# A change to a kernel

A Trainium2 kernel in raw Bass for eight cores. Each change is traced through the code before it is run; then its result is given, and at the end why.

## The inputs

From the reference program:

~~~python
D_MODEL = 1024
BATCH = 1
SEQ = 1024
DEPTH = 1
CHUNK = 64
N_META = 16
N_HEADS = 8
HEAD_DIM = 64
V_HEAD_DIM = 2 * HEAD_DIM
QK_COLS = N_HEADS * 2 * HEAD_DIM
ATTN_WIDTH = N_HEADS * V_HEAD_DIM
ROPE_DIMS = HEAD_DIM // 4
ROPE_THETA = 500000.0
Q_BLOCK = 128
NEG_INF = -1e30
CONV_WIDTH = D_MODEL
CONV_K = 31
SPLIT_IDX = [QK_COLS, 2 * QK_COLS, 2 * QK_COLS + ATTN_WIDTH,
             2 * QK_COLS + ATTN_WIDTH + 2 * CONV_WIDTH]
IN_COLS = 2 * QK_COLS + ATTN_WIDTH + 2 * CONV_WIDTH + 2 * D_MODEL
PEER_HEADS = 8
PEER_KEYS = 128
PEER_N = PEER_KEYS * PEER_KEYS
PEER_DKEY = 256
PEER_TOPK = 16
PEER_TOKEN_BLOCK = 128
LN_EPS = 1e-5
DEEPNORM_ALPHA = (2 * DEPTH) ** 0.25
DEEPNORM_BETA = (8 * DEPTH) ** -0.25
kernel_name = "hybrid_diffattn_conformer_peer_block"
~~~

The reference program's inputs, by name, type and shape, before any split over the cores:

~~~text
x: float32 [1, 1024, 1024]
meta: float32 [16, 1024]
ln_in_g: float32 [1024]
ln_in_b: float32 [1024]
w_in: float32 [1, 1024, 7168]
b_in: float32 [1, 7168]
lambda_q1: float32 [1, 64]
lambda_k1: float32 [1, 64]
lambda_q2: float32 [1, 64]
lambda_k2: float32 [1, 64]
subln_g: float32 [1, 128]
w_attn_proj: float32 [1, 1024, 1024]
dw_kernel: float32 [1, 31, 1024]
dw_bias: float32 [1, 1024]
conv_ln_g: float32 [1, 1024]
conv_ln_b: float32 [1, 1024]
w_conv_proj: float32 [1, 1024, 1024]
b_conv_proj: float32 [1, 1024]
w_out: float32 [1, 1024, 1024]
b_out: float32 [1, 1024]
ln1_g: float32 [1, 1024]
ln1_b: float32 [1, 1024]
peer_wq: float32 [1, 1024, 2048]
peer_subkeys: float32 [1, 8, 2, 128, 128]
peer_u: float32 [1, 16384, 1024]
peer_v: float32 [1, 16384, 1024]
ln2_g: float32 [1, 1024]
ln2_b: float32 [1, 1024]
~~~

## The kernel

This version passes the check below. Parts that the changes do not touch are left out, as marked.

~~~python
import math
import concourse.bass as bass
from concourse import mybir
F32 = mybir.dt.float32
F32R = mybir.dt.float32r
U32 = mybir.dt.uint32
ACT = mybir.ActivationFunctionType
ALU = mybir.AluOpType
AX = mybir.AxisListType
CORES = 8
P = 128
D = 1024
KD = D // P
T = 1024
M = 16
L = T + M
# ... lines 17 to 20 left out
TAPS = 31
PAD = TAPS - 1
K = 16
KEYS = 128
HALF = 4
TILES = T // P + 1
BANK = 512
# ... lines 28 to 33 left out
OWN = PAD
META = PAD + T
COLS = PAD + L
C_QKV = 0
C_GLU = C_QKV + 12
C_QKV2 = C_GLU + 16
C_FILL = C_QKV2 + 12
# ... lines 41 to 80 left out
class Chain:
    def __init__(self, eng, sem):
        self.eng, self.sem, self.n = eng, sem, 0
    def mark(self, ins):
        ins.then_inc(self.sem, 1)
        self.n += 1
        return self.n
    def then(self, ins):
        self.eng.wait_ge(self.sem, self.mark(ins))
def row(ap, n=P):
    return ap.rearrange("(o d) -> o d", o=1).to_broadcast([n, ap.shape[0]])
def tile_cols(t):
    if t == TILES - 1:
        return META, M
    return OWN + t * P, P
def encoder_block(nc, A, out):
    def sem(name):
        return nc.alloc_semaphore(name=name)
    base = 16512
    def place(name, shape, at, dt=F32):
        return nc.alloc_sbuf_tensor_at(name, shape, dt, offset=base + at)
    KB = 1024
    identity = place("identity", [P, P], 0)
# ... lines 104 to 106 left out
    KT = X + 2 * HT
    VA = KT + HALF * L * 4
# ... lines 109 to 111 left out
    v_sb = place("v_sb", [P, TILES, BANK], VA)
    W = VA + TILES * BANK * 4
    h_own = place("h_own", [P, D], W)
    UP = W + 4 * KB
    u_pad = place("u_pad", [P, KD, PAD + P], UP)
    YC = UP + KD * (PAD + P) * 4
    y_conv = place("y_conv", [P, KD, P], YC)
    MK = YC + 4 * KB
    kmask = place("kmask", [P, L], MK, F32R)
    PR = MK + L * 4
    prob = place("prob", [P, 2, L], PR)
    slot_at = [512 + 4 * KB * j for j in range(16)] + [TAIL + 4 * KB, TAIL + 8 * KB, VA, VA + 4 * KB, VA + 14 * KB, PR + 4 * KB]
    raw_slot = [place(f"raw{j}", [P, D], x) for j, x in enumerate(slot_at)]
    part_slot = [place(f"part{j}", [P, D], x, F32R) for j, x in enumerate(slot_at)]
    ring = Ring()
    WT = PR + 2 * L * 4
    wT = place("wT", [P, TILES, P], WT)
    QT = WT + TILES * P * 4
# ... lines 130 to 136 stand in the diff
    k_tok = place("k_tok", [P, 2, BANK], PR)
    rot = place("rot", [P, 4, 8, ROT], PR + 4 * KB)
    glu_t = place("glu_t", [P, 2, PAD + P], YC)
    glu_a = place("glu_a", [P, 2, PAD + P], YC + 1280)
    glu_parts = place("glu_parts", [P, 2, PAD + P], YC + 2560)
    prod = [place("prod0", [P, 4, P], PR + 5 * KB), place("prod1", [P, 4, P], QT + 4 * KB)]
    mask_raw = place("mask_raw", [P, L], QT + 2 * KB)
    qk_bias = place("qk_bias", [P, D], WT)
    def beside(name, r):
        return place(name, [P, BANK], (X + r * COLS * 4 + 640 + 31) // 32 * 32)
# ... lines 147 to 150 left out
    oT_hi = place("oT_hi", [P, 4, P], VA + 8 * KB, F32R)
    oT_lo = place("oT_lo", [P, 4, P], VA + 10 * KB, F32R)
    oT_late = place("oT_late", [P, 4, P], VA + 12 * KB)
    y_tok = place("y_tok", [P, D], UP)
    z = place("z", [P, KD, P], YC)
    o_sq = place("o_sq", [P, 2, HALF, P], YC)
    ln1_g, ln1_b, out_bias = ([beside(f"{x}{f}", 2 * i + f) for f in range(2)]
                              for i, x in enumerate(("ln1_g", "ln1_b", "out_bias")))
    merged = place("merged", [P, D], KT)
# ... lines 160 to 162 left out
    res = place("res", [P, D], KT + 12 * KB)
# ... lines 164 to 166 left out
    h1 = place("h1", [P, D], TAIL)
# ... lines 168 to 175 left out
    ln2_g = place("ln2_g", [P, D], X)
    ln2_b = place("ln2_b", [P, D], X + 4 * KB)
    final = place("final", [P, D], X + 8 * KB)
    sub = place("sub", [P, 2 * HEADS, KEYS], MK)
    q_tok = place("q_tok", [P, 2, BANK], G + 8 * KB)
# ... lines 181 to 207 left out
    hmask = small("hmask", [P, PAD])
# ... lines 209 to 217 left out
    mv = small("mv", [P, 2, 2])
# ... lines 219 to 223 left out
    iota = small("iota", [P, KEYS])
    eps = small("eps", [P, 1])
    ln_sum = small("ln_sum", [P, 2, 3])
# ... lines 227 to 236 stand in the diff
    halved, mask_made, lam_sum, lam_exp = sem("halved"), sem("mask_made"), sem("lam_sum"), sem("lam_exp")
    glu_copied, glu_sum, glu_ev, u_done, u_masked = sem("glu_copied"), sem("glu_sum"), sem("glu_ev"), sem("u_done"), sem("u_masked")
    tap_done, conv_done = sem("tap_done"), sem("conv_done")
    pj, qk_ev, qk_rope, tk, tk_ev, v_ev = (sem(x) for x in ("pj", "qk_ev", "qk_rope", "tk", "tk_ev", "v_ev"))
    at_s, at_mx, at_ex, at_rr, at_mix = (sem("at_" + x) for x in ("s", "mx", "ex", "rr", "mix"))
    at_rest = sem("at_rest")
    at_tr, at_wt, at_o, at_oev = (sem("at_" + x) for x in ("tr", "wt", "o", "oev"))
    y_tr, y_ev, y_var, y_std, y_hat = (sem("y_" + x) for x in ("tr", "ev", "var", "std", "hat"))
    z_tr, z_s, z_hi, z_lo = (sem("z_" + x) for x in ("tr", "s", "hi", "lo"))
    tgb_in, cdb_in, ga_ev, ga_th = (sem(x) for x in ("tgb_in", "cdb_in", "ga_ev", "ga_th"))
    o_small, o_var, o_std, o_norm = (sem("o_" + x) for x in ("small", "var", "std", "norm"))
    o_biased = sem("o_biased")
    o_tr, o_hi, o_lo = (sem("o_" + x) for x in ("tr", "hi", "lo"))
    m_done, m_tr, m_hi, m_lo, m_late = (sem("m_" + x) for x in ("done", "tr", "hi", "lo", "late"))
    o_late = sem("o_late")
    ln1_in, r_var, r_std, h1_done = (sem(x) for x in ("ln1_in", "r_var", "r_std", "h1_done"))
    h_tr, h_hi, h_lo, h_all = (sem("h_" + x) for x in ("tr", "hi", "lo", "all"))
    sub_in = sem("sub_in")
    qy_ev, qy_tr, qy_tev, qy_s, qy_sev = (sem("qy_" + x) for x in ("ev", "tr", "tev", "s", "sev"))
    cv_found, cv_exp, picked, p_tr, p_ev = (sem(x) for x in ("cv_found", "cv_exp", "picked", "p_tr", "p_ev"))
    ge, g_mm, g_ev = (sem(x) for x in ("ge", "g_mm", "g_ev"))
    hot_dve, hot_act, hot_bare = (sem(x) for x in ("hot_dve", "hot_act", "hot_bare"))
    vt, cf_done, ch, cl = sem("vt"), sem("cf_done"), sem("ch"), sem("cl")
    ln2_in, f_first, f_var, f_std = (sem(x) for x in ("ln2_in", "f_first", "f_var", "f_std"))
    f_done, f_out = sem("f_done"), sem("f_out")
    ATTN_ORDER = (2, 3, 0, 1, 6, 7, 4, 5)
    OUT_ORDER = (0, 1, 4, 5, 2, 3, 6, 7)
    def chunk_source(i):
        if C_ATTN <= i < C_OUT:
# ... lines 266 to 271 stand in the diff
    def hi(i):
        return part_slot[ring.hi[i]][:, :]
    def lo(i):
# ... lines 275 to 278 left out
    S = [five[:, 0:L], five[:, 5 * BANK - L:5 * BANK]]
    REST = L - 2 * BANK
    KEY_RUNS = [[(0, BANK), (BANK, BANK), (2 * BANK, REST)], [(REST, BANK), (REST + BANK, BANK), (0, REST)]]
# ... lines 282 to 284 left out
    FILL = 7
    def fill_bank(g):
        return FILL if g < len(FILL_GROUPS) - 1 else 4
# ... lines 288 to 293 stand in the diff
        return [(0, PAD, 0), (PAD, M, META)]
    def ln_bank(f):
        return 6 + f
# ... lines 297 to 302 left out
    def taps_until(u):
        return 4 * u if u <= TILES else 4 * TILES + 5 * (u - TILES)
    def qkv_first(half):
# ... lines 306 to 328 stand in the diff
                    sp.wait_ge(at_o, HEADS)
# ... lines 330 to 337 stand in the diff
            for f in range(2):
                w = slice(f * BANK, f * BANK + BANK)
                sp.wait_ge(f_done, f + 1)
                sp.dma_start(out[:, w], final[:, w]).then_inc(f_out, 16)
            sp.wait_ge(f_out, 32)
        @block.gpsimd
# ... lines 344 to 357 stand in the diff
                             (lamv[:, 0, :], row(A["lambda_q1"])), (lamv[:, 1, :], row(A["lambda_k1"])),
                             (lamv[:, 2, :], row(A["lambda_q2"])), (lamv[:, 3, :], row(A["lambda_k2"])),
                             (sub_g[:, 0:1], A["subln_col"]), (iota[:, :], A["iota"])):
                pool.dma_start(dst, src).then_inc(param_in, 16)
            pool.wait_ge(at_o, HALF)
            pool.dma_start(qk_bias[:, :], row(A["qk_bias"][1])).then_inc(qkb_in, 16)
            pool.wait_ge(used, C_FILL)
            def bias_rows(dst, name, halves, count):
                for g, half_row in zip(halves, dst):
                    pool.dma_start(half_row[:, :], row(A[name][g * BANK:g * BANK + BANK])).then_inc(count, 16)
            bias_rows(tg, "gate_bias", range(4), tgb_in)
            for dst, name, count in ((cd, "b_conv_proj", cdb_in), (v_bias, "v_bias", vb_in), (out_bias, "b_out", ln1_in),
                                     (ln1_g, "ln1_g", ln1_in), (ln1_b, "ln1_b", ln1_in)):
                bias_rows(dst, name, range(2), count)
            pool.wait_ge(used, C_OUT + 6)
            pool.dma_start(sub[:, :, :], A["subkeys"]).then_inc(sub_in, 16)
        @block.tensor
        def _(pe):
            def three(dst, w_hi, w_lo, x_hi, x_lo, first, last):
                nc.tensor.matmul(dst, w_hi, x_hi, start=first, stop=False)
                nc.tensor.matmul(dst, w_hi, x_lo, start=False, stop=False)
                return nc.tensor.matmul(dst, w_lo, x_hi, start=False, stop=last)
            def project(dst, x_hi, x_lo, first_chunk, quarters=range(4), halves=None):
                for q in quarters:
# ... lines 382 to 385 left out
                    for e in range(2):
                        k = 2 * q + e
                        w = slice(e * BANK, e * BANK + BANK)
                        ins = three(dst, x_hi[:, k, :], x_lo[:, k, :], hi(c)[:, w], lo(c)[:, w], k == 0, k == KD - 1)
                    ins.then_inc(used, 1)
            def whole(dst, xs, c, first, last):
                pe.wait_ge(raw_in[ring.raw[c]], ring.landed[c])
                for e in range(2):
                    ins = nc.tensor.matmul(dst, xs[e], raw(c)[:, e * BANK:e * BANK + BANK], start=first and e == 0,
                                           stop=last and e == 1)
                ins.then_inc(used, 1)
            def turn_half(src, f, banks, done, count):
                pe.wait_ge(done, f + 1)
                for k in range(4):
                    ins = nc.tensor.transpose(PS[:, banks[f], k * P:k * P + P],
                                              src[:, (4 * f + k) * P:(4 * f + k + 1) * P], identity[:, :])
                ins.then_inc(count, 1)
            def turn(src, banks, count):
                for f in range(2):
                    for k in range(4):
                        ins = nc.tensor.transpose(PS[:, banks[f], k * P:k * P + P],
                                                  src[:, (4 * f + k) * P:(4 * f + k + 1) * P], identity[:, :])
                    ins.then_inc(count, 1)
            def turn_ln(j):
                n = LN_ROWS[j]
                src = h_own[:, :] if j == 0 else xn[:, j % 2, :]
                pe.wait_ge(ln_xn, j + 1)
                if j:
                    pe.wait_ge(ln_lo, 2 * j)
                for f in range(2):
                    for k in range(4):
# ... lines 417 to 423 stand in the diff
                    pe.wait_ge(glu_copied, x)
                c = C_GLU + x
                pe.wait_ge(lo_made, ring.made[c])
# ... lines 427 to 436 left out
            def branch_piece(x):
# ... lines 438 to 441 left out
                elif g and q == 0:
# ... lines 443 to 445 left out
                project(PS[:, fill_bank(g), :], zT_hi if conv else own_hi, zT_lo if conv else own_lo, C_FILL + 4 * g,
                        [q])
            def qkv_unit(half, u):
# ... lines 449 to 461 stand in the diff
                        k = 2 * q + e
                        w = slice(e * BANK, e * BANK + BANK)
                        ins = three(PS[0:n, bank, :], hT_hi[:, k, c0:c0 + n], hT_lo[:, k, c0:c0 + n],
                                    hi(c)[:, w], lo(c)[:, w], k == 0, k == KD - 1)
                    if one:
                        ins.then_inc(used, 1)
                if not one:
                    ins.then_inc(pj, 1)
            def turn_qk(half, u):
# ... lines 471 to 474 left out
                for h in range(HALF):
                    ins = nc.tensor.transpose(PS[:, 4 + u % 2, h * P:h * P + n], k_tok[0:n, u % 2, h * P:h * P + P],
                                              identity[0:n, 0:n])
# ... lines 478 to 500 left out
            def turn_weights(half, h, runs):
# ... lines 502 to 506 left out
                for b in runs:
# ... lines 508 to 510 left out
                    for j in range(j0, j0 + count):
                        n = P if j < TILES - 1 else M
                        bank, at = W_AT[j]
                        ins = nc.tensor.transpose(PS[0:n, bank, at:at + P], prob[:, 1, j * P:j * P + n],
                                                  identity[:, :])
                    ins.then_inc(at_tr, 1)
            def sum_values(half, h):
                g = half * HALF + h
                for j in range(TILES):
                    if j == 0:
                        pe.wait_ge(at_wt, 3 * g + 2)
                    elif j == W_RUNS[2][0]:
                        pe.wait_ge(at_wt, 3 * g + 3)
                    n = P if j < TILES - 1 else M
                    ins = nc.tensor.matmul(PS[:, 6, 0:P], wT[0:n, j, :], v_sb[0:n, j, h * P:h * P + P],
                                           start=(j == 0), stop=(j == TILES - 1))
# ... lines 527 to 542 stand in the diff
                        pe.wait_ge(at_oev, HALF)
                        pe.wait_ge(glu_copied, 2 * KD)
                        turn(y_conv[:, :, :].rearrange("p k t -> p (k t)"), (6, 7), y_tr)
# ... lines 546 to 549 left out
                if half == 0:
                    pe.wait_ge(ln_lo, 2 * TILES)
# ... lines 552 to 577 left out
            for f in range(2):
# ... lines 579 to 581 left out
                for k in range(HALF):
                    ins = nc.tensor.transpose(PS[:, 6 + f, k * P:k * P + P], o_all[:, f * HALF + k, :], identity[:, :])
                ins.then_inc(o_tr, 1)
            def early(dst, x_hi, x_lo, first_chunk, first, last):
                for e in range(2):
                    c = first_chunk + e
                    pe.wait_ge(lo_made, ring.made[c])
                    for y in range(2):
                        k, w = 2 * e + y, slice(y * BANK, y * BANK + BANK)
                        ins = three(dst, x_hi[:, k, :], x_lo[:, k, :], hi(c)[:, w], lo(c)[:, w], first and k == 0,
                                    last and k == 3)
                    ins.then_inc(used, 1)
            def late(dst, x, first_chunk, first, last):
                for e in range(2):
                    whole(dst, [x[:, 2 * e + y, :] for y in range(2)], first_chunk + e, first and e == 0, last and e == 1)
# ... lines 597 to 613 left out
            def turn_query(g):
# ... lines 615 to 617 left out
                for j in range(4):
                    ins = nc.tensor.transpose(PS[:, 2 + g % 2, j * P:j * P + P], q_tok[:, g % 2, j * P:j * P + P],
                                              identity[:, :])
# ... lines 621 to 646 left out
            def turn_act(b):
# ... lines 648 to 652 left out
                for j in range(4):
                    ins = nc.tensor.transpose(PS[:, 2 + b % 2, j * P:j * P + P],
                                              act_tab[:, (4 * b + j) * P:(4 * b + j + 1) * P], identity[:, :])
                ins.then_inc(vt, 1)
            pe.wait_ge(h_all, 1)
            for i in range(C_V - C_U):
# ... lines 659 to 668 left out
                elif i == 1:
                    score_query(3)
                elif i == PICKS:
                    pe.wait_ge(picked, 1)
                    for j in range(3):
                        ins = nc.tensor.transpose(PS[:, 2, j * P:j * P + P],
                                                  pick[:, j, :, :].rearrange("p h k -> p (h k)"), identity[:, :])
                    ins.then_inc(p_tr, 1)
                elif i >= COEFS and i - COEFS in (0, 2):
# ... lines 678 to 680 left out
            def second(i, f):
# ... lines 682 to 684 left out
                w = slice(f * BANK, f * BANK + BANK)
# ... lines 686 to 700 left out
        def _(act):
            made = 0
            def high(upto):
                nonlocal made
                for i in range(made, min(upto, CHUNKS)):
                    if i in WHOLE:
                        continue
                    act.wait_ge(raw_in[ring.raw[i]], ring.landed[i])
                    if ring.parts_before[i] is not None:
                        act.wait_ge(used, ring.parts_before[i] + 1)
                    nc.scalar.activation(hi(i), raw(i), ACT.Copy).then_inc(hi_made, 1)
                made = max(made, min(upto, CHUNKS))
# ... lines 713 to 725 stand in the diff
                act.wait_ge(ln_var, j + 1)
                n, u = LN_ROWS[j], j % 2
                nc.scalar.activation(std[0:n, u, 1:2], std[0:n, u, 0:1], ACT.Sqrt).then_inc(ln_std, 1)
            def high_ln(j):
                for f in range(2):
                    act.wait_ge(ln_tr, 2 * j + f + 1)
                    for r0, n, c0 in ln_cols(j):
                        ins = nc.scalar.activation(hT_hi[:, 4 * f:4 * f + 4, c0:c0 + n],
                                                   half_tiles(ln_bank(f), f)[:, :, r0:r0 + n], ACT.Copy)
                    ins.then_inc(ln_hi, 1)
            def high_turned(dst, banks, turned, count, scale=1.0, halves=range(2)):
                for f in halves:
                    act.wait_ge(turned, f + 1)
                    nc.scalar.activation(dst[:, 4 * f:4 * f + 4, :], half_tiles(banks[f], f), ACT.Copy,
# ... lines 740 to 745 left out
            def tap_products(upto):
                nonlocal taken
                for x in range(taken, min(upto, 2 * TAPS)):
# ... lines 749 to 753 left out
                    for y in range(4):
                        j = 4 * q + y
                        src = u_pad[:, j, k:k + P]
                        if k == 0:
                            ins = nc.scalar.activation(y_conv[:, j, :], src, ACT.Identity, bias=chan[:, 2, j:j + 1],
                                                       scale=taps[:, j, 0:1])
                        else:
                            ins = nc.scalar.activation(prod[q][:, y, :], src, ACT.Copy, scale=taps[:, j, k:k + 1])
# ... lines 762 to 764 left out
            high(1)
            high_ln(0)
            high(2)
            root(1)
            high(4)
            act.wait_ge(eps_set, 1)
            ln_moments(2)
            def qk_copy(half, u):
# ... lines 773 to 779 stand in the diff
            def v_copy(half, u):
                t = unit_tile(u)
                _, n = tile_cols(t)
                qkv_done(act, half, u)
                nc.scalar.activation(v_sb[0:n, t, :], PS[0:n, u % 4, :], ACT.Copy).then_inc(v_ev, 1)
            def exp_map(half, h, m):
# ... lines 786 to 793 left out
                nc.scalar.activation(prob[:, m, :], S[m], ACT.Exp, bias=negmax[:, m:m + 1],
                                     accum_out=sums[:, g % 2, m:m + 1]).then_inc(at_ex, 1)
            def weights_copy(g, runs):
                for b in runs:
# ... lines 798 to 803 left out
                    if b == 2:
                        bank, at = W_AT[TILES - 1]
                        ins = nc.scalar.activation(wT[0:M, TILES - 1, :], PS[0:M, bank, at:at + P], ACT.Copy)
# ... lines 807 to 812 left out
            def squares(f):
                act.wait_ge(o_biased, f + 1)
                nc.scalar.activation(o_sq[:, 1, :, :], o_all[:, f * HALF:f * HALF + HALF, :], ACT.Square,
                                     scale=2.0 ** -70).then_inc(o_small, 1)
            for half in range(2):
                first = qkv_first(half)
                fill = C_FILL if half else C_GLU
                if half:
# ... lines 821 to 832 stand in the diff
                        high(fill + 2)
                    if 1 <= u <= 10:
                        qk_copy(half, u - 1)
                    if half == 1 and u == 2 * TILES:
                        for f in range(2):
                            act.wait_ge(y_tr, f + 1)
                            nc.scalar.activation(y_tok[:, f * BANK:f * BANK + BANK], PS[:, 6 + f, :],
# ... lines 840 to 844 left out
                    elif u == TILES + 2:
                        act.wait_ge(mask_in, 32)
# ... lines 847 to 855 left out
                high(fill + 4)
                exp_map(half, 0, 0)
                exp_map(half, 0, 1)
                if half:
                    for f in range(2):
                        act.wait_ge(z_tr, f + 1)
                        for k in range(4 * f, 4 * f + 4):
                            ins = nc.scalar.activation(z[:, k, :], PS[:, 5 + f, (k % 4) * P:(k % 4 + 1) * P], ACT.Silu,
                                                       bias=chan[:, 4, k:k + 1], scale=chan[:, 3, k:k + 1])
                        ins.then_inc(z_s, 1)
                for h in range(HALF):
# ... lines 867 to 869 left out
                    high(fill + 4 * h + AHEAD[half] + 6)
# ... lines 871 to 877 left out
                    high(fill + 4 * h + AHEAD[half] + 8)
                    if half == 0:
                        glu_out(2 * h + 1)
                    elif h == 0:
# ... lines 882 to 886 left out
                    elif h == 1:
# ... lines 888 to 892 left out
            high(C_FILL + 22)
            squares(1)
            high(C_ATTN)
            act.wait_ge(o_var, 1)
            nc.scalar.activation(o_ms[:, 1, :], o_ms[:, 1, :], ACT.Sqrt).then_inc(o_std, 1)
            high(C_ATTN + 2)
            high(C_ATTN + 3)
# ... lines 900 to 902 left out
            high(C_ATTN + 4)
            gate_out(len(FILL_GROUPS) - 1)
            high(C_OUT + 1)
            high_turned(mT_hi, (2, 3), m_tr, m_hi, 0.5, [0])
            high(C_OUT + 4)
            act.wait_ge(m_tr, 2)
            nc.scalar.activation(mT_late[:, :, :], half_tiles(3, 1), ACT.Copy, scale=0.5).then_inc(m_late, 1)
            high(C_QUERY + 2)
# ... lines 911 to 926 left out
            for g in range(4):
                high(C_QUERY + 4 * g + 8)
# ... lines 929 to 954 left out
            for i in range(C_V - C_U):
                n, q = divmod(i, 4)
                high(C_U + i + 5)
                if q == 3:
                    act.wait_ge(used, C_U + i + 1)
                    nc.scalar.activation(act_tab[:, n * BANK:n * BANK + BANK], PS[:, 6 + n % 2, :],
# ... lines 961 to 964 left out
                elif i == 1:
                    score_copy(3)
                elif i == SEARCH + 24:
                    act.wait_ge(cv_found, 1)
                    nc.scalar.activation(pick[:, 2, :, :], pick[:, 2, :, :], ACT.Exp).then_inc(cv_exp, 1)
                elif i == PICKS:
# ... lines 971 to 973 left out
                elif i in (COEFS + 2, COEFS + 5):
# ... lines 975 to 979 left out
            for i in range(KEYS):
                high(C_V + i + 5)
# ... lines 982 to 986 left out
        def _(dve):
            c = Chain(dve, chain)
            made = 0
            def low(upto):
                nonlocal made
                for i in range(made, min(upto, CHUNKS)):
                    if i in WHOLE:
                        continue
                    dve.wait_ge(hi_made, ring.made[i])
                    nc.vector.tensor_tensor(lo(i), raw(i), hi(i).bitcast(F32),
                                            ALU.subtract).then_inc(lo_made, 1)
                made = max(made, min(upto, CHUNKS))
            def moments(x, n, u, count):
                nc.vector.bn_stats(stats[0:n, 0, :], x[0:n, 0:BANK])
                c.then(nc.vector.bn_stats(stats[0:n, 1, :], x[0:n, BANK:D]))
                variance(n, u, count)
            def variance(n, u, count):
                c.then(nc.vector.bn_aggr(mv[0:n, u, :], stats[0:n, :, :].rearrange("p a b -> p (a b)")))
                nc.vector.tensor_scalar(std[0:n, u, 0:1], mv[0:n, u, 1:2], LN_EPS, None, ALU.add).then_inc(count, 1)
            def norm(j):
# ... lines 1007 to 1022 stand in the diff
            def low_ln(j):
                for f in range(2):
                    dve.wait_ge(ln_hi, 2 * j + f + 1)
                    for r0, n, c0 in ln_cols(j):
                        ins = nc.vector.tensor_tensor(hT_lo[:, 4 * f:4 * f + 4, c0:c0 + n],
                                                      half_tiles(ln_bank(f), f)[:, :, r0:r0 + n],
                                                      hT_hi[:, 4 * f:4 * f + 4, c0:c0 + n].bitcast(F32), ALU.subtract)
                    ins.then_inc(ln_lo, 1)
            def low_turned(dst, high_part, banks, high_made, count, scale, halves=range(2)):
                for f in halves:
                    k = slice(4 * f, 4 * f + 4)
                    dve.wait_ge(high_made, f + 1)
                    nc.vector.scalar_tensor_tensor(dst[:, k, :], half_tiles(banks[f], f), scale,
                                                   high_part[:, k, :].bitcast(F32), ALU.mult,
                                                   ALU.subtract).then_inc(count, 1)
            def glu_add(x):
# ... lines 1039 to 1042 left out
                dst = (glu_a if value else glu_t)[:, j % 2, :]
                if x:
                    dve.wait_ge(glu_sum, x)
                nc.vector.tensor_copy(glu_parts[:, :, :], PS[:, FILL, 0:2 * (PAD + P)]
                                      .rearrange("p (s t) -> p s t", s=2)).then_inc(glu_copied, 1)
                dve.wait_ge(glu_copied, x + 1)
                nc.vector.scalar_tensor_tensor(dst, glu_parts[:, 0, :], chan[:, 1 - value, j:j + 1],
# ... lines 1050 to 1074 left out
            norm(0)
            low(1)
            low_ln(0)
            low(2)
            norm(1)
            low(4)
            def qk_out(half, u):
                t = unit_tile(u)
                _, n = tile_cols(t)
                done = half * 10 + u
# ... lines 1085 to 1091 stand in the diff
                dve.wait_ge(qk_rope, done)
                xm = x.rearrange("p (x d) -> p x d", d=HD)
                r1, r2 = xm[:, :, 0:ROT], xm[:, :, ROT:2 * ROT]
                cs, sn = (y[0:n, t, :].unsqueeze(1).to_broadcast([n, 8, ROT]) for y in (cos_t, sin_t))
                for j, (a, b) in enumerate(((r1, cs), (r2, sn), (r2, cs), (r1, sn))):
                    ins = nc.vector.tensor_tensor(rot[0:n, j, :, :], a, b, ALU.mult)
                c.then(ins)
                nc.vector.tensor_tensor(r1, rot[0:n, 0, :, :], rot[0:n, 1, :, :], ALU.subtract)
# ... lines 1100 to 1116 left out
            def branch_add(x):
                kind, g = FILL_GROUPS[x]
                dst = tg[g] if kind == "gate" else cd[g]
# ... lines 1120 to 1122 left out
                nc.vector.tensor_tensor(dst[:, :], PS[:, fill_bank(x), :], dst[:, :], ALU.add).then_inc(ga_ev, 1)
# ... lines 1124 to 1136 left out
            for half in range(2):
                first = qkv_first(half)
                fill = C_FILL if half else C_GLU
                if half == 1:
                    dve.wait_ge(u_done, KD)
                    nc.vector.tensor_tensor(u_pad[:, :, 0:PAD], u_pad[:, :, 0:PAD],
                                            hmask[:, :].unsqueeze(1).to_broadcast([P, KD, PAD]),
# ... lines 1144 to 1159 stand in the diff
                        low(fill + 2)
                    if u <= TILES:
                        qk_out(half, u)
                    if half:
                        add_taps(taps_until(u))
                    if half == 1 and u == 2 * TILES:
                        dve.wait_ge(y_ev, 2)
                        moments(y_tok, P, 0, y_var)
                        dve.wait_ge(y_std, 1)
                        c.then(nc.vector.reciprocal(std[:, 0, 1:2], std[:, 0, 1:2]))
                        nc.vector.tensor_scalar(y_tok[:, :], y_tok[:, :], mv[:, 0, 0:1], std[:, 0, 1:2], ALU.subtract,
                                                ALU.mult).then_inc(y_hat, 1)
                if half == 0:
                    dve.wait_ge(param_in, 9 * 16)
# ... lines 1174 to 1178 left out
                    c.then(nc.vector.tensor_tensor(lam[:, 2:3], lam[:, 0:1], lam[:, 1:2], ALU.subtract))
# ... lines 1180 to 1185 left out
                low(fill + 3)
                if half == 0:
                    glu_add(1)
                low(fill + 4)
                mix(half, 0)
                for h in range(HALF):
                    low(fill + 4 * h + AHEAD[half] + 4)
                    if h + 1 < HALF:
                        maxima(half, h + 1)
                    if half == 0:
                        glu_add(4 * h + 2)
                        low(fill + 4 * h + 7)
                        glu_add(4 * h + 3)
                        glu_mix(2 * h)
                    else:
                        branch_add(h)
                        low(fill + 4 * h + AHEAD[half] + 6)
                    if half == 1 and h == 0:
                        for f in range(2):
                            k = slice(4 * f, 4 * f + 4)
                            dve.wait_ge(z_hi, f + 1)
                            nc.vector.tensor_tensor(zT_lo[:, k, :], z[:, k, :], zT_hi[:, k, :].bitcast(F32),
                                                    ALU.subtract).then_inc(z_lo, 1)
                    if half == 1 and h == 1:
                        mean_squares(0)
                    if half == 1 and h == 2:
                        dve.wait_ge(ln1_in, 96)
                        for f in range(2):
                            w = slice(f * BANK, f * BANK + BANK)
                            nc.vector.scalar_tensor_tensor(h_own[:, w], h_own[:, w], ALPHA, out_bias[f][:, :], ALU.mult,
                                                           ALU.add).then_inc(halved, 1)
                    if h + 1 < HALF:
                        mix(half, h + 1)
                        if half == 0:
                            glu_add(4 * h + 4)
                            low(fill + 4 * h + 8)
# ... lines 1222 to 1224 left out
            low(C_FILL + 22)
            mean_squares(1)
            low(C_FILL + 23)
# ... lines 1228 to 1237 left out
            low(C_ATTN)
# ... lines 1239 to 1248 left out
            low(C_ATTN + 3)
            low_turned(oT_lo, oT_hi, (6, 7), o_hi, o_lo, sub_g[:, 1:2], [0])
            low(C_ATTN + 7)
# ... lines 1252 to 1255 left out
            for f in range(2):
                w = slice(f * BANK, f * BANK + BANK)
# ... lines 1258 to 1304 left out
            def search(x):
# ... lines 1306 to 1327 left out
                elif x == 21:
                    nc.vector.tensor_tensor(pick[:, 2, :, :], cv[:, :, :], cv[:, :, 0:1].to_broadcast([P, HEADS, K]),
                                            ALU.subtract).then_inc(cv_found, 1)
# ... lines 1331 to 1373 left out
            def low_coef(b):
                dve.wait_ge(ch, b + 1)
                nc.vector.tensor_tensor(c_lo[:, b % 2, :, :], gate_tab[:, 4 * b:4 * b + 4, :],
                                        c_hi[:, b % 2, :, :].bitcast(F32), ALU.subtract).then_inc(cl, 1)
# ... lines 1378 to 1437 left out
    for half in range(2):
# ... lines 1439 to 1472 left out
    for core in range(CORES):
        order = [core] + [x for x in range(CORES) if x != core]
        flat = frames.reshape(T, D)
        before = flat[core * P - PAD:core * P] if core else np.concatenate([meta[:PAD - M], meta])
# ... lines 1477 to 1504 left out
~~~

## The check

Each version is built for the chip and then run in the instruction-level simulator with its race detector on. The run must end, and the outputs must be finite and agree with the reference within bounds. A version can fail by a data race, a semaphore race, a deadlock, NaN or inf, wrong values, a read of memory that it has not written, or a refusal by the build. The simulator fills memory that was never written with NaN and refuses most reads of bytes that still belong to an earlier tile.

## Change 1, to the kernel above

~~~diff
--- before.py
+++ after.py
@@ -130,7 +130,7 @@
     qT = place("qT", [P, HALF, P], QT)
     o_all = place("o_all", [P, HEADS, P], QT + 2 * KB)
     SM = QT + 6 * KB + 64
-    xin = place("xin", [P, 2, D], VA)
+    xin = [place(f"xin{j}", [P, D], x) for j, x in enumerate((VA, VA + 4 * KB, YC))]
     xn = place("xn", [P, 2, D], VA + 8 * KB)
     ln_g = place("ln_g", [P, D], UP)
     ln_b = place("ln_b", [P, D], UP + 4 * KB)
@@ -227,10 +227,10 @@
     PS = nc.alloc_psum_tensor("ps", [P, 8, BANK], F32)
     raw_in = [sem(f"raw_in{j}") for j in range(SLOTS)]
     hi_made, lo_made, used = sem("hi_made"), sem("lo_made"), sem("used")
-    first_in, rope_in, mask_in, param_in = sem("first_in"), sem("rope_in"), sem("mask_in"), sem("param_in")
+    identity_in, ln_g_in, ln_b_in = sem("identity_in"), sem("ln_g_in"), sem("ln_b_in")
+    rope_in, mask_in, param_in = sem("rope_in"), sem("mask_in"), sem("param_in")
     qkb_in, vb_in = sem("qkb_in"), sem("vb_in")
-    x_first = [sem("x_first0"), sem("x_first1")]
-    x_in = [sem("x_in0"), sem("x_in1")]
+    x_in = [sem(f"x_in{j}") for j in range(3)]
     x_used, ln_var, ln_std, ln_xn = sem("x_used"), sem("ln_var"), sem("ln_std"), sem("ln_xn")
     ln_tr, ln_hi, ln_lo = sem("ln_tr"), sem("ln_hi"), sem("ln_lo")
     chain, act_chain, eps_set = sem("chain"), sem("act_chain"), sem("eps_set")
@@ -266,6 +266,9 @@
             return A["weights"][C_ATTN + ATTN_ORDER[i - C_ATTN]]
         if C_OUT <= i < C_QUERY:
             return A["weights"][C_OUT + OUT_ORDER[i - C_OUT]]
+        for first in (C_QKV, C_QKV2):
+            if first <= i < first + 8:
+                return A["weights"][first + (i - first + 4) % 8]
         if i < C_U:
             return A["weights"][i]
         return A["u"][i - C_U] if i < C_V else A["v"][i - C_V]
@@ -288,6 +291,7 @@
     def half_tiles(bank, f, n=P):
         return PS[:, bank, :].rearrange("p (k c) -> p k c", k=4)[:, :, 0:n]
     LN_ROWS = [P] * 8 + [PAD + M]
+    LN_AT = [3, 3, 2, 1, 0, 0, 0, 0]
     def ln_cols(j):
         if j < TILES - 1:
             return [(0, P, OWN + j * P)]
@@ -306,23 +310,25 @@
         return C_QKV2 if half else C_QKV
     def qkv_done(eng, half, u):
         first = qkv_first(half)
-        if u == 0:
+        if u == TILES - 1:
             eng.wait_ge(used, first + 4)
         elif u == TILES:
             eng.wait_ge(used, first + 8)
         elif u == 2 * TILES:
             eng.wait_ge(used, first + 12)
         else:
-            eng.wait_ge(pj, half * 16 + (u if u < TILES else u - 1))
+            eng.wait_ge(pj, half * 16 + (u + 1 if u < TILES else u - 1))
     def unit_tile(u):
-        return 0 if u == 0 else (u - 1) % TILES
+        return u if u < TILES else 0 if u == TILES else u - TILES - 1
+    def landed_x(eng, j):
+        eng.wait_ge(x_in[j % 3], 16 * (j // 3 + 1))
     with nc.Block() as block:
         @block.sync
         def _(sp):
-            sp.dma_start(xin[:, 0, :], A["x"][0]).then_inc(x_first[0], 16)
-            for dst, src in ((ln_g[:, :], row(A["ln_in_g"])), (ln_b[:, :], row(A["ln_in_b"])),
-                             (identity[:, :], A["identity"])):
-                sp.dma_start(dst, src).then_inc(first_in, 16)
+            sp.dma_start(xin[0][:, :], A["x"][0]).then_inc(x_in[0], 16)
+            sp.dma_start(identity[:, :], A["identity"]).then_inc(identity_in, 16)
+            sp.dma_start(ln_g[:, :], row(A["ln_in_g"])).then_inc(ln_g_in, 16)
+            sp.dma_start(ln_b[:, :], row(A["ln_in_b"])).then_inc(ln_b_in, 16)
             in_values = min(i for i in range(CHUNKS) if ring.raw[i] >= 18)
             for i in range(CHUNKS):
                 if i == in_values:
@@ -330,8 +336,10 @@
                 if ring.raw_before[i] is not None:
                     sp.wait_ge(used, ring.raw_before[i] + 1)
                 sp.dma_start(raw(i), chunk_source(i)).then_inc(raw_in[ring.raw[i]], 16)
-                if i == 1:
-                    sp.dma_start(xin[:, 1, :], A["x"][1]).then_inc(x_first[1], 16)
+                if i == 0:
+                    sp.dma_start(xin[1][:, :], A["x"][1]).then_inc(x_in[1], 16)
+                elif i == 3:
+                    sp.dma_start(xin[2][:, :], A["x"][2]).then_inc(x_in[2], 16)
             sp.wait_ge(vt, 8)
             sp.dma_start(ln2_g[:, :], row(A["ln2_g"])).then_inc(ln2_in, 16)
             sp.dma_start(ln2_b[:, :], row(A["ln2_b"])).then_inc(ln2_in, 16)
@@ -344,14 +352,14 @@
         def _(pool):
             for dst, src in ((cos_t[:, :, :], A["rope_cos"]), (sin_t[:, :, :], A["rope_sin"])):
                 pool.dma_start(dst, src).then_inc(rope_in, 16)
-            for j in range(2, TILES):
+            pool.wait_ge(x_used, 1)
+            pool.dma_start(qk_bias[:, :], row(A["qk_bias"][0])).then_inc(qkb_in, 16)
+            for j in range(3, TILES):
                 pool.wait_ge(x_used, j - 1)
                 if j < TILES - 1:
-                    pool.dma_start(xin[:, j % 2, :], A["x"][j]).then_inc(x_in[j % 2], 16)
+                    pool.dma_start(xin[j % 3][:, :], A["x"][j]).then_inc(x_in[j % 3], 16)
                 else:
-                    pool.dma_start(xin[0:PAD + M, j % 2, :], A["halo_meta"]).then_inc(x_in[j % 2], 16)
-                if j == 2:
-                    pool.dma_start(qk_bias[:, :], row(A["qk_bias"][0])).then_inc(qkb_in, 16)
+                    pool.dma_start(xin[j % 3][0:PAD + M, :], A["halo_meta"]).then_inc(x_in[j % 3], 16)
             for dst, src in ((mask_raw[:, :], A["kmask"]), (qsel_raw[:, :], A["qsel"])):
                 pool.dma_start(dst, src).then_inc(mask_in, 16)
             for dst, src in ((chan[:, :, :], A["chan"]), (taps[:, :, :], A["taps"]), (hmask[:, :], A["hmask"]),
@@ -417,7 +425,7 @@
                         ins = nc.tensor.transpose(PS[:, ln_bank(f), k * P:k * P + n],
                                                   src[0:n, (4 * f + k) * P:(4 * f + k + 1) * P], identity[0:n, 0:n])
                     ins.then_inc(ln_tr, 1)
-            pe.wait_ge(first_in, 48)
+            pe.wait_ge(identity_in, 16)
             def glu_piece(x):
                 n = PAD + P
                 if x:
@@ -449,13 +457,15 @@
                 t = unit_tile(u)
                 c0, n = tile_cols(t)
                 bank = u % 4
-                first = qkv_first(half) + (0 if u == 0 else 4 if u <= TILES else 8)
-                one = u in (0, TILES, 2 * TILES)
+                first = qkv_first(half) + (0 if u < TILES else 4 if u == TILES else 8)
+                one = u in (TILES - 1, TILES, 2 * TILES)
                 if u >= 4 + 10:
                     pe.wait_ge(v_ev, half * TILES + u - 13)
                 elif u >= 4:
                     pe.wait_ge(qk_ev, half * 10 + u - 3)
                 for q in range(4):
+                    if half == 0 and u + 1 < TILES and q == LN_AT[u]:
+                        turn_ln(u + 1)
                     c = first + q
                     pe.wait_ge(lo_made, ring.made[c])
                     for e in range(2):
@@ -527,16 +537,12 @@
                 ins.then_inc(at_o, 1)
             turn_ln(0)
             for half in range(2):
-                if half == 0:
-                    pe.wait_ge(ln_lo, 2)
-                else:
+                if half:
                     pe.wait_ge(at_ex, 2 * HALF)
                     pe.wait_ge(at_wt, 3 * HALF)
                 for u in range(2 * TILES + 1):
-                    if half == 0 and 1 <= u <= TILES:
-                        if u < TILES:
-                            turn_ln(u)
-                        pe.wait_ge(ln_lo, 2 * u)
+                    if half == 0 and u < TILES:
+                        pe.wait_ge(ln_lo, 2 * u + 2)
                     qkv_unit(half, u)
                     if half == 1 and u == 2 * TILES - 1:
                         pe.wait_ge(conv_done, 2 * (TAPS - 1))
@@ -713,13 +719,13 @@
             c = Chain(act, act_chain)
             def ln_moments(j):
                 n, u = LN_ROWS[j], j % 2
-                act.wait_ge(x_in[u], 16 * (j // 2))
+                landed_x(act, j)
                 act.wait_ge(ln_tr, 2 * (j - 1))
                 total, shift, square = (ln_sum[0:n, u, x:x + 1] for x in range(3))
-                c.then(nc.scalar.activation(xn[0:n, u, :], xin[0:n, u, :], ACT.Identity, accum_out=total))
+                c.then(nc.scalar.activation(xn[0:n, u, :], xin[j % 3][0:n, :], ACT.Identity, accum_out=total))
                 nc.scalar.activation(mv[0:n, u, 0:1], total, ACT.Copy, scale=1.0 / D)
                 c.then(nc.scalar.activation(shift, total, ACT.Copy, scale=-1.0 / D))
-                c.then(nc.scalar.activation(xn[0:n, u, :], xin[0:n, u, :], ACT.Square, bias=shift, accum_out=square))
+                c.then(nc.scalar.activation(xn[0:n, u, :], xin[j % 3][0:n, :], ACT.Square, bias=shift, accum_out=square))
                 nc.scalar.activation(std[0:n, u, 1:2], square, ACT.Sqrt, bias=eps[0:n, :],
                                      scale=1.0 / D).then_inc(ln_std, 1)
             def root(j):
@@ -773,7 +779,7 @@
                 c0, n = tile_cols(unit_tile(u))
                 act.wait_ge(tk, half * 10 + u + 1)
                 src = half_tiles(4 + u % 2, 0, n)
-                if u == 0:
+                if u == TILES:
                     nc.scalar.activation(qT[:, :, :], src, ACT.Copy, scale=HD ** -0.5).then_inc(tk_ev, 1)
                 else:
                     nc.scalar.activation(kT[:, :, c0 - OWN:c0 - OWN + n], src, ACT.Copy).then_inc(tk_ev, 1)
@@ -821,12 +827,12 @@
                     act.wait_ge(u_masked, 1)
                 high(first + 6)
                 for u in range(2 * TILES + 1):
-                    if half == 0 and 1 <= u < TILES:
-                        high_ln(u)
-                        if u + 2 < TILES:
-                            ln_moments(u + 2)
-                    if u == 0:
-                        high(first + 10)
+                    if half == 0 and u + 1 < TILES:
+                        high_ln(u + 1)
+                        if u + 3 < TILES:
+                            ln_moments(u + 3)
+                    if u == TILES - 1:
+                        high(first + 8)
                     if u == TILES:
                         high(first + 12)
                     if u == TILES + 3:
@@ -1007,16 +1013,18 @@
                 n, u = LN_ROWS[j], j % 2
                 dst = h_own[:, :] if j == 0 else xn[0:n, u, :]
                 if j < 2:
-                    dve.wait_ge(x_first[u], 16)
-                    moments(xin[:, u, :], n, u, ln_var)
+                    landed_x(dve, j)
+                    moments(xin[j % 3], n, u, ln_var)
                     if j == 0:
-                        dve.wait_ge(first_in, 48)
+                        dve.wait_ge(ln_g_in, 16)
                 else:
                     dve.wait_ge(ln_std, j + 1)
-                nc.vector.scalar_tensor_tensor(dst, xin[0:n, u, :], mv[0:n, u, 0:1], ln_g[0:n, :], ALU.subtract,
+                nc.vector.scalar_tensor_tensor(dst, xin[j % 3][0:n, :], mv[0:n, u, 0:1], ln_g[0:n, :], ALU.subtract,
                                                ALU.mult).then_inc(x_used, 1)
                 dve.wait_ge(ln_std, j + 1)
                 c.then(nc.vector.reciprocal(std[0:n, u, 1:2], std[0:n, u, 1:2]))
+                if j == 0:
+                    dve.wait_ge(ln_b_in, 16)
                 dve.wait_ge(x_used, j + 1)
                 nc.vector.scalar_tensor_tensor(dst, dst, std[0:n, u, 1:2], ln_b[0:n, :], ALU.mult,
                                                ALU.add).then_inc(ln_xn, 1)
@@ -1085,7 +1093,7 @@
                 qkv_done(dve, half, u)
                 if u >= 2:
                     dve.wait_ge(tk, done - 1)
-                bias = qk_bias[0:n, (0 if u == 0 else BANK):(BANK if u == 0 else D)]
+                bias = qk_bias[0:n, (0 if u == TILES else BANK):(BANK if u == TILES else D)]
                 x = k_tok[0:n, u % 2, :]
                 nc.vector.tensor_tensor(x, PS[0:n, u % 4, :], bias, ALU.add).then_inc(qk_ev, 1)
                 dve.wait_ge(qk_ev, done + 1)
@@ -1144,16 +1152,15 @@
                                             ALU.mult).then_inc(u_masked, 1)
                     dve.wait_ge(at_tr, 3 * HALF)
                 low(first + 6)
-                low(first + 8)
                 dve.wait_ge(qkb_in, 16 * (half + 1))
                 dve.wait_ge(rope_in, 32)
                 for u in range(2 * TILES + 1):
-                    if half == 0 and 1 <= u < TILES:
-                        if u + 1 < TILES:
-                            norm(u + 1)
-                        low_ln(u)
-                    if u == 1:
-                        low(first + 10)
+                    if half == 0 and u + 1 < TILES:
+                        if u + 2 < TILES:
+                            norm(u + 2)
+                        low_ln(u + 1)
+                    if u == TILES - 1:
+                        low(first + 8)
                     if u == TILES:
                         low(first + 12)
                     if u == TILES + 3:
~~~

### Trace

1. The diff in order.
- `xin` becomes three tiles at VA, VA+4 KB and YC.
- `first_in` splits into `identity_in`, `ln_g_in`, `ln_b_in`; `x_first` goes and `x_in` has three entries.
- `chunk_source` rotates the first eight QKV chunks; `LN_AT` is new.
- `qkv_done` and `unit_tile` put the nine key units first, then the query unit, u = 9.
- The sync queue loads xin[0], identity, ln_g, ln_b, then xin[1] after chunk 0 and xin[2] after chunk 3.
- The gpsimd queue loads qk_bias after x_used 1, then x tiles 3 to 8.
- PE waits for identity only; `turn_ln(u + 1)` moves inside `qkv_unit`.
- ACT and DVE index `xin[j % 3]`, run layernorm one unit earlier, and move the query branch and the high/low calls.

2. Unit renumbering: do counts still match waits? u = 0..7 each increment `pj`, giving 1..8, and `qkv_done` waits u + 1. u = 8 takes chunks first..first+3 with `one` true, and the wait is `used` first+4. u = 9 takes first+4..first+7, wait first+8. u = 10 makes pj 9, which is u - 1; u = 17 makes 16. In half 1 the base is 16. These agree.

3. Rotation: position 0 reads weights[first+4], position 4 reads weights[first+0], and 8..11 are unchanged. Keys formerly took first+4..+7 and the query first..+3, so the content follows. Bias takes columns 0..511 at u = 9 and 512..1023 elsewhere, and `qT` is written at u = 9 from tile 0. Consistent.

4. Does the layernorm pipeline deadlock? PE: turn_ln(0), then unit 0 waits `ln_lo` 2. ACT runs high_ln(0), root(1), ln_moments(2), the last waiting ln_tr 2, which turn_ln(0) gives. Inside unit 0 at q = 3, turn_ln(1) waits ln_xn 2 (norm(1), before the DVE loop) and ln_lo 2. Then DVE u = 0 runs norm(2), needing ln_std 3 from ln_moments(2), and low_ln(1), needing ln_hi 4 from high_ln(1). ACT's ln_moments(3) follows high_ln(1) and needs ln_tr 4. A middle trip, u = 4: turn_ln(5) at q = 0 waits ln_xn 6; norm(5) ran at DVE u = 3. Last, u = 7: turn_ln(8) waits ln_xn 9, and norm(8) ran at u = 6. Unit 8 waits ln_lo 18, and low_ln(8) gives it. No cycle appears in the printed lines.

5. Weights before use: low(first+6) and high(first+6) cover the key chunks 0..3; at u = 8 both engines reach first+8 before `qk_out(8)` and before unit 9 can finish. At u = 9 they reach first+12 for the value units. Closed as far as these lines go.

6. Reuse of xin by the gpsimd loads. Tile 3 goes into xin[0] after x_used 2; norm(0) has raised 1. Tile 8 goes into xin[2] after x_used 7, while tile 5 is the sixth. ACT's reads of tile j complete before `ln_std` j+1, which norm(j) waits on before its reader raises x_used. `landed_x`: j = 2 waits x_in[2] at 16, j = 5 at 32, j = 8 at 48. The counts match, and each next load on a semaphore follows use of the previous tile.

7. What else occupies the new place YC? Sizes: `YC = UP + KD * (PAD + P) * 4` = UP + 8·158·4 = UP + 5056. xin[2] is [P, 1024] fp32, 4096 bytes, hence UP+5056 .. UP+9152. `y_conv`, `glu_t`, `glu_a`, `glu_parts`, `z` and `o_sq` share YC, but glu work comes after the unit loop on DVE, after norm(8) there, and the others are written in half 1. Those are later tenants.

8. The other tenants near UP: `ln_g = place("ln_g", [P, D], UP)` spans UP .. UP+4096. `ln_b = place("ln_b", [P, D], UP + 4 * KB)` spans UP+4096 .. UP+8192. So xin[2] and ln_b share UP+5056 .. UP+8192, that is 3136 bytes per partition, ln_b columns 240 to 1023. Before the change both xin buffers lay in VA .. VA+8 KB, clear of this.

9. Could the two lifetimes be disjoint? ln_b is read by the last instruction of every norm(j), j = 0..8: `nc.vector.scalar_tensor_tensor(dst, dst, std[...], ln_b[0:n, :], ...)`. xin[2] is live for tiles 2, 5 and 8, so both are needed at the same time; a single address cannot hold both.

10. Is there any order between the writes? The sync queue issues `sp.dma_start(ln_b[:, :], ...)` with `ln_b_in`, then chunks 0..3, then `sp.dma_start(xin[2][:, :], A["x"][2])`. No line between waits on `ln_b_in`. The printed conditional waits concern at_o and `used`. The slots are 22 in all, and the ring's assignment is left out. The Trainium skill's DMA page states that two DMAs through one engine or queue are not ordered in their writes, and only the completion semaphore orders them. So ln_b's load and xin[2]'s load are two unordered writes of the same bytes.

11. Readers as well: norm(0) waits `ln_b_in` 16 and reads ln_b, while xin[2]'s DMA was issued with no wait on `ln_xn` or any DVE progress. norm(1) likewise reads ln_b unguarded against that DMA. From norm(2) on, `landed_x` in ln_moments(2) gives an order, but ln_b columns 240 and up then hold token data, so values would also be wrong. Tiles 5 and 8 overwrite the region again: tile 5 waits x_used 4, raised by norm(3)'s first instruction, while norm(3)'s last may still read ln_b.

12. `qk_bias` at WT after x_used 1: wT's first writer lies in half 0 attention, past DVE's use of the bias. Closed. PE's identity has its own semaphore and wait. Closed.

13. Weighing: the counting and ordering changes hold, but xin[2] at YC lies on 3136 bytes of live ln_b, with an unordered DMA write against DMA write and against the reads in norm(0) and norm(1). The race detector is expected to report first: a data race in SBUF.

Verdict before the run: it fails with a data race (chance of passing: 3 in 100).

### Result

The version failed with a data race.

~~~text
RaceCondition: Single-core race (core 0)
WRITE(xin2_107) without proper synchronization with prior op WRITE(ln_b_110) that updates ln_b_in to 16, but this WRITE only waited on ln_b_in >= 0. Both are SDMA packets (numbered per (queue, engine) ring, over the whole run, in the order their producers registered them): prior is packets on HWDGE queue of SP (qSPDynamicHW) engines 0,1,2,3,4,5,6,7,8,9,10,11,12,13,14,15 (#3 on engine 0); current is packets on HWDGE queue of SP (qSPDynamicHW) engines 0,1,2,3,4,5,6,7,8,9,10,11,12,13,14,15 (#9 on engine 0): same ring (engine 0), but no packet from #3 up to (not including) #9 carries DMB or WB, an [cut]
Prior Instruction I-203 :  SP DMACopy out=[dt.float32@ln_b_110_set:[[1024, 128], [1, 1024]]] in=[dt.float32@in_ln_in_b_set:[[0, 128], [1, 1024]]] queue=qSPDynamicHW mode=Copy oob_is_err=True cce_op=AluOpType.bypass single_packet=False ant_dge_precooked=True  update:S[ln_b_in]+=16
Current Instruction I-209 :  SP DMACopy out=[dt.float32@xin2_107_set:[[1024, 128], [1, 1024]]] in=[dt.float32@in_x_set+262144:[[1024, 128], [1, 1024]]] queue=qSPDynamicHW mode=Copy oob_is_err=True cce_op=AluOpType.bypass single_packet=False ant_dge_precooked=True  update:S[x_in2]+=16
~~~

## Trying a fix

Steps 8 to 10 found it: WRITE(ln_b_110), I-203, and WRITE(xin2_107), I-209, are SP loads into shared bytes with no ln_b_in wait between. Ordering alone would destroy live ln_b; xin[2] needs other bytes. MK offers 4160, and its kmask likely comes after layernorm.

~~~diff
--- before.py
+++ after.py
@@ -131,5 +131,5 @@
     o_all = place("o_all", [P, HEADS, P], QT + 2 * KB)
     SM = QT + 6 * KB + 64
-    xin = [place(f"xin{j}", [P, D], x) for j, x in enumerate((VA, VA + 4 * KB, YC))]
+    xin = [place(f"xin{j}", [P, D], x) for j, x in enumerate((VA, VA + 4 * KB, MK))]
     xn = place("xn", [P, 2, D], VA + 8 * KB)
     ln_g = place("ln_g", [P, D], UP)
~~~

MK starts at UP+9152, past the end of ln_b at UP+8192, and 4096 bytes fit below PR. ACT reaches its mask_in wait at u = TILES + 2, after high_ln(8), whose ln_tr wait follows the last xin[2] reads. The risks are an early tenant of MK in a left-out line and a second fault in the renumbered units that the early stop hid. The printed counts close, so passing is likely. Chance of passing: 84 in 100.

The patched version stopped with an error in the simulator.

~~~text
RuntimeError: Attempt to update semaphore #133 x_in0 in software dma but it must start at 0 and instead its value is 16
~~~

### A second try, on top of the first

The run got past the first fault: no race on ln_b is reported, so the first cause held, and one that it hid now shows. Semaphore #133, x_in0, is first raised to 16 by SP's load of xin[0]; the gpsimd loop then updates it with tile 3's load, a software DMA, which requires a semaphore that starts at 0. Change 1 folded x_first, the SP counts, into x_in. The same slip stands at x_in[1] with tiles 1 and 4, and at x_in[2] with tiles 2 and 5. A repair can give tiles 0, 1 and 2 counts of their own and leave x_in to gpsimd. Each x_in[j % 3] then reaches 16 * (j // 3), 16 for tiles 3 to 5 and 32 for 6 to 8. The branch belongs in landed_x, which ACT and DVE share.

~~~diff
--- before.py
+++ after.py
@@ -231,4 +231,5 @@
     rope_in, mask_in, param_in = sem("rope_in"), sem("mask_in"), sem("param_in")
     qkb_in, vb_in = sem("qkb_in"), sem("vb_in")
+    x_first = [sem(f"x_first{j}") for j in range(3)]
     x_in = [sem(f"x_in{j}") for j in range(3)]
     x_used, ln_var, ln_std, ln_xn = sem("x_used"), sem("ln_var"), sem("ln_std"), sem("ln_xn")
@@ -322,9 +323,12 @@
         return u if u < TILES else 0 if u == TILES else u - TILES - 1
     def landed_x(eng, j):
-        eng.wait_ge(x_in[j % 3], 16 * (j // 3 + 1))
+        if j < 3:
+            eng.wait_ge(x_first[j], 16)
+        else:
+            eng.wait_ge(x_in[j % 3], 16 * (j // 3))
     with nc.Block() as block:
         @block.sync
         def _(sp):
-            sp.dma_start(xin[0][:, :], A["x"][0]).then_inc(x_in[0], 16)
+            sp.dma_start(xin[0][:, :], A["x"][0]).then_inc(x_first[0], 16)
             sp.dma_start(identity[:, :], A["identity"]).then_inc(identity_in, 16)
             sp.dma_start(ln_g[:, :], row(A["ln_in_g"])).then_inc(ln_g_in, 16)
@@ -338,7 +342,7 @@
                 sp.dma_start(raw(i), chunk_source(i)).then_inc(raw_in[ring.raw[i]], 16)
                 if i == 0:
-                    sp.dma_start(xin[1][:, :], A["x"][1]).then_inc(x_in[1], 16)
+                    sp.dma_start(xin[1][:, :], A["x"][1]).then_inc(x_first[1], 16)
                 elif i == 3:
-                    sp.dma_start(xin[2][:, :], A["x"][2]).then_inc(x_in[2], 16)
+                    sp.dma_start(xin[2][:, :], A["x"][2]).then_inc(x_first[2], 16)
             sp.wait_ge(vt, 8)
             sp.dma_start(ln2_g[:, :], row(A["ln2_g"])).then_inc(ln2_in, 16)
~~~

Every x_in semaphore is now raised only by gpsimd and starts at 0, and SP raises only x_first. The x_used waits still order each reload after the last reads, and the later count on a semaphore after the earlier wait. Three more semaphores are allocated, likely within the 256 on the core, of which some are reserved. The stop came early, so the renumbered units and the MK placement remain untried; their printed counts hold, which leaves a moderate risk. Chance of passing: 82 in 100.

The patched version passed the check.

The run confirms both patches together: `xin[2]` at `MK`, and separate counts for SP and gpsimd. They cure both faults in the simulator; the patched version was not run on a chip. That `kmask` comes after layernorm was guessed from left-out lines, and the pass fits it. The patch gives up only one shared count per buffer, at three more semaphores, and keeps the third buffer and the new unit order. The printed code shows no further place to mend.

## Why change 1 failed

The rule that decides the first fault comes from the Trainium skill's DMA page: a later DMA may finish its write before an earlier one, even on one queue, and only the completion semaphore orders them. Before the change both halves of `xin` lay at VA, clear of `ln_b`, so no wait was needed.

The second fault has a rule of its own, shown by the simulator's message: a semaphore that a software DMA updates must start at 0. Before the change `x_first` took the SP loads and `x_in` only the gpsimd loads, which kept the two apart.

A chip would be harmed by the overlap: `norm` reads `ln_b` for every tile while `xin[2]` is in use, so one address cannot hold both, whichever write lands last (not run). What a chip does with a count shared by SP and gpsimd was not tried.

The trace in hindsight. Step 8 decided the first fault, with the overlap of 3136 bytes, and step 10 found that no wait stands between the two loads.

One overstatement, in step 11: "ln_b columns 240 and up then hold token data". Nothing orders the two first writes, so either can land last. If `ln_b` lands last, its columns are right at first and `xin[2]` holds bias values in those bytes. Wrong values follow either way, not run.

The trace missed the second fault. Step 6 says "The counts match", which is true of the arithmetic, but it did not ask which queue raises each count. Step 13's "the counting and ordering changes hold" is therefore too strong: the merged `x_in` was split again.

Step 10 left the ring's assignment open because it is left out; the message settles that no wait covers the pair. In the patched version `xin[2]` starts at UP+9152, so the overlap with the reads of `norm`, named in steps 9 and 11, is gone too.

To carry over. When a change adds a buffer at a hand-computed SBUF offset, add up the byte ranges of every neighbour that is live at the same time, and not only of the names sharing its base. If two DMA loads do share bytes, even on one queue, the second must be ordered after the first one's completion, and after the first tile's last use while that tile is live. When a change merges semaphores, check which queue raises each one as well as the counts: one that a software DMA updates must still be at 0 at its first such update.
